# A change to a kernel

A Trainium2 kernel in raw Bass. Each change is traced through the code before it is run; then its result is given, and at the end why.

## The inputs

From the reference program:

~~~python
D_MODEL = 1024
BATCH = 1
SEQ = 512
DEPTH = 4
N_MIXERS = 3
EPS = 1e-6
N_POOL_LAYERS = (DEPTH + 2) // 3
N_GDN_LAYERS = (DEPTH + 1) // 3
N_MLA_LAYERS = DEPTH // 3
POOL_WIDTH = 2 * D_MODEL
POOL_WINDOWS = (2, 4, 8, 16)
POOL_GROUP = POOL_WIDTH // len(POOL_WINDOWS)
GDN_HEADS = 8
GDN_DK = 128
GDN_DV = 256
GDN_CONV = 4
GDN_CHUNK = 64
GDN_QK = GDN_HEADS * GDN_DK
GDN_V = GDN_HEADS * GDN_DV
GDN_CONV_CH = 2 * GDN_QK + GDN_V
GDN_IN = 2 * GDN_QK + 2 * GDN_V + 2 * GDN_HEADS
MLA_HEADS = 16
MLA_NOPE = 128
MLA_ROPE = 64
MLA_V = 128
MLA_Q_LORA = 768
MLA_KV_LORA = 512
MLA_QK = MLA_NOPE + MLA_ROPE
MLA_WIDTH = MLA_HEADS * MLA_V
MLA_IN = MLA_Q_LORA + MLA_KV_LORA + MLA_ROPE + MLA_WIDTH
ROPE_THETA = 10000.0
Q_BLOCK = 128
DEPTH_2 = 2
CHUNK = 64
QBLOCK = 128
MAX_STREAM_OFFSET = 4096
D_SSD = D_MODEL
SSD_HEADDIM = 64
SSD_HEADS = D_SSD // SSD_HEADDIM
SSD_GROUPS = 4
D_STATE = 128
SSD_CONV = 4
SSD_CHUNK = CHUNK
D_CONV = D_MODEL
CONF_KERNEL = 31
DIFF_HEADS = 8
def setup_inputs(seed=0):
    out = dict(first_inputs(seed))
    for name, value in second_inputs(seed + 1).items():
        if name != "x":
            out[name + "_2"] = value
    return out
def setup_inputs(seed=0):
    import zlib
    import numpy as np
    out = dict(_drawn_inputs(seed))
    spreads = {}
    factors = {'pool_scale': 3.197,
     'gdn_norm_g': 4.18,
     'mla_q_norm_g': 8.0,
     'mla_kv_norm_g': 8.0,
     'a_conv_b_2': 2.768,
     'a_d_skip_2': 2.899,
     'a_dw_b_2': 5.383,
     'a_ln_w_2': 4.267,
     'a_ln_b_2': 8.0,
     'c_q_norm_w_2': 5.064,
     'c_k_norm_w_2': 4.475,
     'c_lq1_2': 4.045,
     'c_lk1_2': 7.879,
     'c_lk2_2': 8.0,
     'c_subln_w_2': 3.91}
    for name, (base, spread) in spreads.items():
        noise = np.random.default_rng([zlib.crc32(name.encode()), seed]).standard_normal(out[name].shape)
        drawn = base * np.exp(spread * noise) if base else spread * noise
        out[name] = __import__('jax').numpy.asarray(drawn.astype(out[name].dtype))
    for name, factor in factors.items():
        out[name] = (out[name] * factor).astype(out[name].dtype)
    return out
~~~

## The kernel

This version passes the check below. Parts that the changes do not touch are left out, as marked.

~~~python
import math
from contextlib import ExitStack
import numpy as np
SEQ, D = 512, 1024
P = 128
KD = D // P
EPS = 1e-6
RING = 4
BANKS = 4
SLOT = 1024
DMA_SCRATCH = 1024
LO_PIECE = 256
# ... lines 13 to 26 left out
class Stream:
    def __init__(self, sections):
        self.sec = {}
        slots, banks, tiles, first, next_bank = [0] * RING, [0] * BANKS, 0, 0, 0
        for name, iters, items in sections:
            s = {"iters": iters, "items": items, "slots0": list(slots), "first": first,
                 "banks0": list(banks), "tiles0": tiles}
            first += iters * len(items)
# ... lines 35 to 64 left out
        pos, before = s["slot"][j]
# ... lines 66 to 70 left out
        b, before, _ = s["tile"][j][m]
        return s["banks0"][b] + before + i * s["per"][1][b]
    def tiles(self, sec, i, j, m):
        s = self.sec[sec]
        _, _, through = s["tile"][j][m]
        return None if through is None else s["tiles0"] + through + i * s["per"][2]
    def plan_ahead(self):
# ... lines 78 to 80 left out
        self.at_start, self.after = [], {x: [] for x in flat}
        for x in flat:
            q = self.pos(x[0], x[2])
            if q in held and (latest is None or flat.index(held[q]) > flat.index(latest)):
                latest = held[q]
            (self.at_start if latest is None else self.after[latest]).append(x)
# ... lines 87 to 96 left out
class Steps:
# ... lines 98 to 101 left out
    def done(self, name):
        self.n += 1
        assert self.counts.setdefault(name, self.n) == self.n, name
        self.counts["per turn"] = max(self.counts.get("per turn", 0), self.n)
        return self.sem, 1
    def of(self, name):
        return self.sem, self.counts.get(name, 1)
    def at(self, name, i=0, ago=0):
        per = self.counts.get("per turn", 1)
        return self.sem, self.counts.get(name, 1) + (i - ago + 1) * per
def program(nc, T, out, counts, layers):
# ... lines 113 to 121 left out
    for kind in layers:
        plan.append((kind, kinds.get(kind, 0)))
# ... lines 124 to 126 left out
    for n, (kind, _) in enumerate(plan):
        SECTIONS += [(f"{name}{n}", iters, items) for name, iters, items in SLOTS.get(kind, [])]
    W = Stream(SECTIONS)
    top = ExitStack()
    with top:
# ... lines 132 to 144 left out
        R = sb("R", [P, SEQ])
        Rt = sb("Rt", [P, SEQ])
        sq = sb("sq", [P, 2, SEQ])
        cst = sb("cst", [P, 2 * P])
        ident = cst[:, 0:P]
        ones = cst[:, P:2 * P]
# ... lines 151 to 155 left out
        def wbank(b):
            return psum[:, BANKS + b, :]
# ... lines 158 to 166 left out
        def load_slot(sp, sec, i, j):
# ... lines 168 to 172 left out
            src = T["weights"][s["first"] + j] if isinstance(i, int) and i == 0 and s["iters"] == 1 else \
                T["weights"][ds(i * len(s["items"]) + (s["first"] + j), 1)].rearrange("a p n -> p (a n)")
# ... lines 175 to 218 left out
        def product(pe, sec, i, j, m, hi, lo, waits=None, k0=0, k1=None, between=None, halves=False):
# ... lines 220 to 222 left out
            k1 = nk if k1 is None else k1
# ... lines 224 to 241 left out
        def tile_done(sec, i, j, m):
            n = W.tiles(sec, i, j, m)
            if n is None:
# ... lines 245 to 252 left out
        def loop(eng, n, body, first=False):
            if first:
                body(0, False)
            if n > 1:
                with eng.Fori(int(first), n - 1) as i:
# ... lines 258 to 302 left out
        def norm(n, gain, summed=False):
# ... lines 304 to 307 left out
            def tile_scalar(act, m):
# ... lines 309 to 311 left out
                if m >= 2:
                    act.wait_ge(*(ve.of(f"summed {max(1, m - 2)}") if summed else te.of(f"sum {m - 2}")))
                act.activation(sq[:, m % 2, :], xT[:, m, :], ACT.Square).then_inc(*ae.done(f"square {m}"))
# ... lines 315 to 327 left out
            def add_square(dve, k):
                if k:
                    dve.wait_ge(*ae.of(f"square {k}"))
                    if k > 1:
                        dve.wait_ge(*ve.of(f"summed {k - 1}"))
                    dve.tensor_tensor(Rt[:, :], sq[:, 0, :] if k == 1 else Rt[:, :], sq[:, k % 2, :], ALU.add)\
                       .then_inc(*ve.done(f"summed {k}"))
            def sum_squares(pe, k):
                emitted["tensor"] = k + 1
                pe.wait_ge(*ae.of(f"square {k}"))
                pe.matmul(wbank(0), ones, sq[:, k % 2, :], start=k == 0, stop=k == KD - 1).then_inc(*te.done(f"sum {k}"))
# ... lines 339 to 341 left out
            def scalar(act):
# ... lines 343 to 346 left out
                act.wait_ge(*te.of(f"sum {KD - 1}"))
# ... lines 348 to 350 left out
                act.activation(R[:, :], Rt[:, :], ACT.Exp, scale=-0.5).then_inc(*ae.done("R"))
            def first_product(pe, sec, i, j):
                first = emitted["tensor"]
                def between(k):
                    if not summed and k >= first:
# ... lines 356 to 360 left out
                if summed:
                    pe.wait_ge(*ve.of(f"summed {KD - 2}"))
                    pe.matmul(wbank(0), ones, Rt[:, :], start=True, stop=False)
                    pe.wait_ge(*ae.of(f"square {KD - 1}"))
                    pe.matmul(wbank(0), ones, sq[:, (KD - 1) % 2, :], start=False, stop=True)\
                      .then_inc(*te.done(f"sum {KD - 1}"))
            def vector(dve):
# ... lines 368 to 373 left out
                dve.wait_ge(*ae.of("R"))
            tails[n] = {"scalar": tile_scalar, "vector": tile_vector, "tensor": tile_tensor}
            return {"scalar": scalar, "vector": vector, "first product": first_product, "then": then}
        def behind(engine, eng, n, m):
            if engine in tails.get(n + 1, {}):
# ... lines 379 to 385 left out
        def merge(*parts):
            out = {"steps": {}}
            for e in ("sync", "gpsimd", "scalar", "vector", "tensor"):
# ... lines 389 to 391 left out
                ss = [s for p in parts for s in p.get("steps", {}).get(e, [])]
# ... lines 393 to 395 left out
        def pool_layer(n, l):
# ... lines 397 to 437 left out
            def tensor(pe):
# ... lines 439 to 444 left out
                for g in range(4):
                    for j in range(8):
                        if g == j == 0:
                            nv["first product"](pe, secs[0], 0, 0)
# ... lines 449 to 455 left out
            def vector(dve):
# ... lines 457 to 460 left out
                def take_u(g, m):
# ... lines 462 to 464 left out
                    dve.tensor_tensor(u[:, m, :], tile(secs[g], m, 0), R[:, :], ALU.mult).then_inc(*taken(secs[g], m, 0))
                def take_gate(g, m):
                    dve.wait_ge(*tile_done(secs[g], 0, 4 + m, 0))
                    dve.tensor_tensor(gate[:, m, :], tile(secs[g], 4 + m, 0), R[:, :], ALU.mult)\
# ... lines 469 to 562 left out
        def even_layer(n, l):
            S = f"even{n}"
            GROUPS, HG, H, TAPS, EARLY = 4, 4, 16, 31, 13
            PADU = TAPS - 1
# ... lines 567 to 569 left out
            ue = sb("e_ue", [P, 2, PADU + SEQ])
# ... lines 571 to 585 left out
            ecs = sb("e_ecs", [P, 2, SEQ])
            Dd = sb("e_D", [P, 2, SEQ])
# ... lines 588 to 593 left out
            conv31 = sb("e_c", [P, KD, SEQ])
            zs = sb("e_zs", [P, KD, SEQ])
            hn = [stg[:, k // 2, 2 + k % 2, :] for k in range(4)] + [ecs[:, k, :] for k in range(2)] + \
                [Dd[:, k, :] for k in range(2)]
            with ExitStack() as until_taps_end:
                area[0] = until_taps_end
                uk = sb("e_uk", [P, GROUPS, PADU + SEQ])
# ... lines 601 to 609 left out
            conv, dw = param("a_conv"), param("a_dw")
# ... lines 611 to 624 left out
            def done(j, m=0):
                return tile_done(S, 0, j, m)
# ... lines 627 to 644 left out
            def summed(dve, m):
                dve.wait_ge(*ae.of(f"squares {m}"))
# ... lines 647 to 658 left out
            def tail_scalar(act, m):
# ... lines 660 to 662 left out
                if m < KD - 1:
                    act.activation(pair[m % 3][:, 0, :], xT[:, m, :], ACT.Square, scale=math.sqrt(EPS))\
                       .then_inc(*ae.done(f"scaled {m}"))
                act.activation(pair[m % 3][:, 1, :], xT[:, m, :], ACT.Square, scale=g1[:, m:m + 1])\
                   .then_inc(*ae.done(f"squares {m}"))
# ... lines 668 to 670 left out
            def sums_tensor(pe):
                last = pair[(KD - 1) % 3]
                pe.wait_ge(*ve.of(f"summed {KD - 2}"))
                pe.matmul(wbank(1), ones, sums[:, 1, :], start=True, stop=False)
                pe.matmul(wbank(3), ones, sums[:, 0, :], start=True, stop=False)
                pe.wait_ge(*ae.of(f"squares {KD - 1}"))
                pe.matmul(wbank(1), ones, last[:, 1, :], start=False, stop=True)
                pe.wait_ge(*ve.of("scaled last"))
                pe.matmul(wbank(3), ones, last[:, 0, :], start=False, stop=True).then_inc(*te.done("norms"))
# ... lines 680 to 686 left out
            def norms_scalar(act):
# ... lines 688 to 690 left out
                act.activation(Rt[:, :], Rt[:, :], ACT.Exp, scale=-0.5).then_inc(*ae.done("R both"))
# ... lines 692 to 694 left out
            def first_norm(act):
                act.wait_ge(*te.of("norms"))
                act.activation(R[:, :], wbank(3), ACT.Ln, scale=1.0 / (D * EPS), bias=bias[:, 0:1])\
                   .then_inc(*ae.done("ln first"))
                act.wait_ge(*ae.of("ln first"))
                act.activation(R[:, :], R[:, :], ACT.Exp, scale=-0.5).then_inc(*ae.done("R first"))
            def norms_vector(dve):
# ... lines 702 to 709 left out
                dve.tensor_copy(Rt[:, :], wbank(1)).then_inc(*ve.done("second sum"))
                dve.wait_ge(*ve.of("second sum"))
# ... lines 712 to 717 left out
                dve.wait_ge(*ae.of("R both"))
# ... lines 719 to 728 left out
                dve.memset(ue[:, :, 0:PADU], 0.0).then_inc(*ve.done("pads of ue"))
                dve.memset(uk[:, :, 0:PADU], 0.0).then_inc(*ve.done("pads of uk"))
                dve.wait_ge(*ae.of("sigmoid 0"))
                dve.tensor_tensor(sg[:, 0, :], sg[:, 0, :], Rt[:, :], ALU.mult).then_inc(*ve.done("sigmoid R"))
                dve.wait_ge(*ve.of("sigmoid R"))
                dve.wait_ge(*ve.of("pads of uk"))
            def residual(dve, k0, k1):
                dve.wait_ge(*ae.of("R first"))
                dve.wait_ge(*ve.of(f"lo {KD - 1}"))
                for k in range(k0, k1):
                    dve.scalar_tensor_tensor(out=xT[:, k, :], in0=xT[:, k, :], scalar=g1[:, k:k + 1], in1=R[:, :],
                                             op0=ALU.mult, op1=ALU.mult).then_inc(*ve.done(f"x {k}"))
            def take_u(dve, c):
# ... lines 742 to 745 left out
                if c > 3 and x == 0:
                    dve.wait_ge(*ve.of(f"conv {c - 4}"))
                dst = uk[:, t, PADU:] if x else ue[:, t % 2, PADU:]
                dve.tensor_tensor(dst, bank(j), sg[:, x, :], ALU.mult).then_inc(*taken(S, j, 0))
            def tap(dve, c, k):
                odd = c % 2
                src = uk[:, c // 2, :] if odd else ue[:, c // 2 % 2, :]
                w, b = dw[:, 32 * c + k:32 * c + k + 1], dw[:, 32 * c + TAPS:32 * c + TAPS + 1]
                here = wbank(2) if odd else wbank(k % 2)
                if k == 0:
                    dve.wait_ge(*free(glu_at(c // 2, 2 * odd + 1)))
                    if c > 1:
                        dve.wait_ge(*ve.of(f"tap {c - 2} {EARLY - 1}" if odd else f"conv {c - 2}"))
                    dve.tensor_scalar(here, src[:, 0:SEQ], w, b, ALU.mult, ALU.add).then_inc(*ve.done(f"tap {c} 0"))
                elif k == 1 and not odd:
                    dve.tensor_scalar(here, src[:, 1:1 + SEQ], w, None, ALU.mult).then_inc(*ve.done(f"tap {c} 1"))
                else:
                    dve.wait_ge(*ve.of(f"tap {c} {k - 1 if odd else k - 2}"))
                    out, old = here, here
                    if k >= (EARLY - 1 if odd else TAPS - 1):
                        out = conv31[:, c, :]
                    if odd and k >= EARLY:
                        old = conv31[:, c, :]
                    dve.scalar_tensor_tensor(out=out, in0=src[:, k:k + SEQ], scalar=w, in1=old, op0=ALU.mult,
                                             op1=ALU.add).then_inc(*ve.done(f"tap {c} {k}"))
            def late_taps(dve, q0, q1):
                for q in range(q0, q1):
                    a, k = 1 + 4 * (q // (TAPS - EARLY)), EARLY + q % (TAPS - EARLY)
                    tap(dve, a, k)
                    tap(dve, a + 2, k)
            def glu_vector(dve, t, other):
                a, b = 2 * t, 2 * t + 1
                take_u(dve, a)
                for k in range(15):
                    tap(dve, a, k)
                    other()
                take_u(dve, b)
                for k in range(15, TAPS):
                    tap(dve, a, k)
                    if k - 15 < EARLY:
                        tap(dve, b, k - 15)
                    other()
                dve.wait_ge(*ve.of(f"tap {a} {TAPS - 1}"))
                dve.tensor_tensor(conv31[:, a, :], conv31[:, a, :], wbank(1), ALU.add).then_inc(*ve.done(f"conv {a}"))
# ... lines 790 to 810 left out
            def dt_vector(dve):
# ... lines 812 to 824 left out
                dve.tensor_scalar(is0, r, 0.0, None, ALU.is_equal).then_inc(*ve.done("is 0"))
                yield
                dve.wait_ge(*ve.of("is 0"))
# ... lines 828 to 892 left out
            def dt_tokens(pe):
                pe.wait_ge(*ae.of("ln first"))
# ... lines 895 to 898 left out
            def dt_sums(pe):
# ... lines 900 to 902 left out
                pe.matmul(wbank(3)[:, 128:192], ones, dts[:, 2, :], start=True, stop=True).then_inc(*te.done("cs"))
# ... lines 904 to 909 left out
            def first_tap(act, g, a):
# ... lines 911 to 914 left out
                act.activation(stg[:, g % 2, x, :], bank(j), ACT.Copy, scale=conv[:, 20 * g + 5 * x + 3:20 * g + 5 * x + 4])\
                   .then_inc(*ae.done(f"{g} tap 3 {x}"))
            def other_taps(dve, g, a):
                x, j = IN_X[a], in_at(g, a)
                for k in (2, 1, 0):
                    s = 3 - k
                    dve.wait_ge(*(ae.of(f"{g} tap 3 {x}") if k == 2 else ve.of(f"{g} tap {k + 1} {x}")))
                    op = dve.scalar_tensor_tensor(out=stg[:, g % 2, x, s:], in0=bank(j)[:, 0:SEQ - s],
                                                  scalar=conv[:, 20 * g + 5 * x + k:20 * g + 5 * x + k + 1],
                                                  in1=stg[:, g % 2, x, s:], op0=ALU.mult, op1=ALU.add)
                    op.then_inc(*(ve.done(f"{g} tap {k} {x}") if k else taken(S, j, 0)))
            def conv_silu(act, g, a):
                x = IN_X[a]
                act.wait_ge(*free(in_at(g, a)))
                act.activation(stg[:, g % 2, x, :], stg[:, g % 2, x, :], ACT.Silu,
                               bias=conv[:, 20 * g + 5 * x + 4:20 * g + 5 * x + 5]).then_inc(*ae.done(f"{g} silu {x}"))
# ... lines 931 to 936 left out
            def work_tensor(pe, i, more, early=None):
                b = i % 2
                pe.wait_ge(*ae.of(f"{i} silu 2"))
                pe.wait_ge(*(ve.of(f"{i - 1} y skip 1") if i else ve.of(f"tap 7 {EARLY - 1}")))
# ... lines 941 to 951 left out
                pe.wait_ge(*(ae.of(f"{i - 1} ln y") if i else ve.of("conv 6")))
                if i == GROUPS - 1:
                    pe.wait_ge(*ae.of("mean"))
# ... lines 955 to 987 left out
                for d in range(2):
                    pe.wait_ge(*ae.of(f"{i} y square {d}"))
                    pe.matmul(wbank(0), ones, ecs[:, d, :], start=d == 0, stop=d == 1).then_inc(*te.done(f"{i} y sum {d}"))
            def y_head(pe, i, h):
# ... lines 992 to 996 left out
                for c in range(NCH):
                    s = slice(c * P, (c + 1) * P)
                    if c:
                        pe.matmul(wbank(b)[r, s], HS[:, c - 1, hc], ecs[:, h % 2, s], start=True, stop=False)
                    last = pe.matmul(wbank(b)[r, s], xd[:, c, hc], Dd[:, h % 2, s], start=c == 0, stop=True)
                last.then_inc(*te.done(f"{i} y {h}"))
            def work_scalar(act, i, between):
# ... lines 1004 to 1006 left out
                for h in range(HG):
# ... lines 1008 to 1010 left out
                    act.activation(ecs[:, h % 2, :], wbank(h % 2), ACT.Exp).then_inc(*ae.done(f"{i} exp cs {h}"))
                    for c in range(NCH):
                        s = slice(c * P, (c + 1) * P)
                        last = act.activation(Dd[:, h % 2, s], wbank(h % 2)[:, s], ACT.Relu, scale=-1.0,
# ... lines 1015 to 1017 left out
                    act.activation(Dd[:, h % 2, :], Dd[:, h % 2, :], ACT.Exp, scale=-1.0)\
                       .then_inc(*ae.done(f"{i} exp d {h}"))
                    between(1 + h)
                for d in range(2):
                    act.wait_ge(*ve.of(f"{i} y z {d}"))
                    act.activation(ecs[:, d, :], yf[:, d, :], ACT.Square).then_inc(*ae.done(f"{i} y square {d}"))
                act.wait_ge(*te.of(f"{i} y sum 1"))
# ... lines 1025 to 1035 left out
            def work_vector(dve, i, between):
# ... lines 1037 to 1047 left out
                        dve.tensor_tensor(dst[:, 2 * h:2 * h + 2, :].rearrange("p c (h v) -> p c h v", h=HG),
                                          wbank(h).rearrange("p (c h v) -> p c h v", c=2, h=HG), c, ALU.mult)\
                           .then_inc(*ve.done(f"{i} {name} {h}"))
                between(0)
                dve.wait_ge(*te.of(f"{i} state 0"))
                dve.tensor_copy(HS[:, 0, :], wbank(2)[:, 0:2 * P]).then_inc(*ve.done(f"{i} state 0"))
                between(1)
                for c in (1, 2):
                    dve.wait_ge(*ve.of(f"{i} state {c - 1}"))
                    e = ecl[:, csc, c:c + 1].rearrange("p h a -> p (h a)").unsqueeze(2).to_broadcast([P, HG, 64])
                    dve.tensor_tensor(HS[:, c, :].rearrange("p (h v) -> p h v", h=HG),
                                      HS[:, c - 1, :].rearrange("p (h v) -> p h v", h=HG), e, ALU.mult)\
                       .then_inc(*ve.done(f"{i} decayed {c}"))
                    dve.wait_ge(*ve.of(f"{i} decayed {c}"))
                    dve.wait_ge(*te.of(f"{i} state {c}"))
                    dve.tensor_tensor(HS[:, c, :], HS[:, c, :], wbank(2 + c % 2)[:, 0:2 * P], ALU.add)\
                       .then_inc(*ve.done(f"{i} state {c}"))
                between(2)
                for h in range(HG):
                    dve.wait_ge(*ae.of(f"{i} exp cs {h}"))
                    dve.tensor_tensor(ecs[:, h % 2, :], ecs[:, h % 2, :], stg[:, b, 3, :], ALU.mult)\
                       .then_inc(*ve.done(f"{i} C exp cs {h}"))
                    dve.wait_ge(*ae.of(f"{i} exp d {h}"))
                    dve.tensor_tensor(Dd[:, h % 2, :], Dd[:, h % 2, :],
                                      cbm[:, :, :].rearrange("p c n -> p (c n)"), ALU.mult).then_inc(*ve.done(f"{i} M {h}"))
                    between(3 + h)
                for d in range(2):
                    dve.wait_ge(*te.of(f"{i} y 3"))
                    dve.scalar_tensor_tensor(out=yf[:, d, :], in0=stg[:, b, d, :], scalar=dskip[:, 2 * i + d:2 * i + d + 1],
                                             in1=wbank(2 + d), op0=ALU.mult, op1=ALU.add)\
                       .then_inc(*ve.done(f"{i} y skip {d}"))
                for d in range(2):
                    dve.wait_ge(*ve.of(f"{i} y skip {d}"))
                    dve.wait_ge(*free(in_at(i, 4 + d)))
                    dve.tensor_tensor(yf[:, d, :], yf[:, d, :], gp[:, b, d, :], ALU.mult).then_inc(*ve.done(f"{i} y z {d}"))
                between(7)
                for d in range(2):
                    dve.wait_ge(*ae.of(f"{i} 1/rms y"))
                    dve.scalar_tensor_tensor(out=yf[:, d, :], in0=yf[:, d, :], scalar=snw[:, 2 * i + d:2 * i + d + 1],
                                             in1=Rt[:, :], op0=ALU.mult, op1=ALU.mult).then_inc(*ve.done(f"{i} y {d}"))
                hi, lo = y_rows(i)
                between(8)
                for d in range(2):
                    dve.wait_ge(*ae.of(f"{i} y hi {d}"))
                    dve.tensor_tensor(lo[d], yf[:, d, :], hi[d].bitcast(F32), ALU.subtract)\
# ... lines 1093 to 1118 stand in the diff
            def ln_silu(act, k):
                act.wait_ge(*ve.of(f"normed {k}"))
                act.activation(conv31[:, k, :], conv31[:, k, :], ACT.Silu, scale=lnw[:, k:k + 1], bias=lnb[:, k:k + 1])\
                   .then_inc(*ae.done(f"silu {k}"))
            def yb_rows(k):
                return (xh[:, k, :], xl[:, k, :]) if k < 6 else (yh[:, k - 4, :], yl[:, k - 4, :])
            def ln_hi(act, k):
                act.wait_ge(*ve.of(f"y {k}"))
                act.wait_ge(*done(in_at(3, 5) if k < 6 else OUTA + 7))
                act.activation(yb_rows(k)[0], conv31[:, k, :], ACT.Copy).then_inc(*ae.done(f"yb hi {k}"))
            def ln_centered(dve, k):
                dve.wait_ge(*ae.of("mean"))
                dve.tensor_tensor(conv31[:, k, :], conv31[:, k, :], R[:, :], ALU.subtract)\
                   .then_inc(*ve.done(f"centered {k}"))
            def ln_normed(dve, k):
                dve.wait_ge(*ae.of("1/std"))
                dve.tensor_tensor(conv31[:, k, :], conv31[:, k, :], R[:, :], ALU.mult).then_inc(*ve.done(f"normed {k}"))
            def ln_y(dve, k):
                dve.wait_ge(*ae.of(f"silu {k}"))
                dve.wait_ge(*free(glu_at(k // 2, 4 + k % 2)))
                dve.tensor_tensor(conv31[:, k, :], conv31[:, k, :], zs[:, k, :], ALU.mult).then_inc(*ve.done(f"y {k}"))
            def ln_lo(dve, k):
                dve.wait_ge(*ae.of(f"yb hi {k}"))
                dve.tensor_tensor(yb_rows(k)[1], conv31[:, k, :], yb_rows(k)[0].bitcast(F32), ALU.subtract)\
                   .then_inc(*ve.done(f"yb lo {k}"))
            def tensor(pe):
                raw_tensor(pe)
                lo_ready_k = [ve.of(f"lo {k}") for k in range(KD)]
                for k in range(KD):
                    product(pe, S, 0, glu_at(0, 2), 0, xh, xl, lo_ready_k, k, k + 1)
                    product(pe, S, 0, glu_at(0, 3), 0, xh, xl, None, k, k + 1)
                for t in range(GROUPS):
                    for j in range(6):
                        if t or j > 3:
                            product(pe, S, 0, glu_at(t, j), 0, xh, xl)
                        if (t, j) == (1, 5):
                            product(pe, S, 0, DT, 0, xh, xl)
                        if (t, j) == (2, 0):
                            dt_tokens(pe)
                        if (t, j) == (2, 5):
                            dt_sums(pe)
                        if (t, j) == (3, 3):
                            dt_rows(pe)
                for a in range(6):
# ... lines 1163 to 1179 left out
                for i in range(GROUPS - 1):
# ... lines 1181 to 1186 left out
                work_tensor(pe, GROUPS - 1, lambda count: fill(rest, count), lambda: ln_var(pe))
                for _ in rest:
                    pass
                for m in range(KD):
                    product(pe, S, 0, OUTB + m, 0, xh, xl, [ve.of(f"yb lo {k}") for k in range(6)])
                end = [[yb_rows(k)[a] for k in (6, 7)] + y_rows(3)[a] for a in range(2)]
                for m in range(KD):
                    product(pe, *out3_at(m), *end, [ve.of(f"yb lo {k}") for k in (6, 7)] +
                            [ve.of(f"3 y lo {k}") for k in range(2)])
                    behind("tensor", pe, n, m)
            def scalar(act):
                act.dma_start(mU[:, :], T["gdn_masks"][:, 0:P]).then_inc(mask_in, 16)
                norms_scalar(act)
                for t in range(GROUPS):
                    for x in range(2):
                        glu_scalar(act, t, x)
                        if (t, x) == (2, 0):
                            dt_scalar(act, 1)
                        if (t, x) == (2, 1):
                            dt_scalar(act, 2)
                        if (t, x) == (3, 0):
                            dt_scalar(act, 3)
                    gate_scalar(act, t)
                    if t == 0:
                        first_norm(act)
                    if t == 1:
                        hi_after(act, S, 0, DT, True)
                        dt_scalar(act, 0)
                for a in range(6):
                    hi_after(act, S, 0, in_at(0, a), True)
                    if a < 4:
                        first_tap(act, 0, a)
                    if 0 < a < 5:
                        conv_silu(act, 0, a - 1)
                    if a >= 4:
                        z_silu(act, 0, a - 4)
                def turn(i):
                    def between(p):
                        if 1 <= p <= 4:
                            hi_after(act, S, 0, in_at(i + 1, p - 1), True)
                            first_tap(act, i + 1, p - 1)
                        if p == 4:
                            for a in range(4):
                                conv_silu(act, i + 1, a)
# ... lines 1231 to 1236 stand in the diff
                for i in range(GROUPS - 1):
                    turn(i)
                def last_between(p):
                    if p == 0:
                        ln_scalar(act, 1)
                    for m in {1: (0, 1), 2: (2,), 3: (3, 4), 4: (5,), 5: (6,)}.get(p, ()):
                        hi_after(act, S, 0, OUTA + m, True)
                    for k in {2: range(4), 4: range(4, KD)}.get(p, ()):
                        ln_silu(act, k)
# ... lines 1246 to 1252 stand in the diff
                    ln_hi(act, k)
                for m in range(KD):
                    hi_after(act, S, 0, OUTB + m, True)
                for m in range(KD):
                    behind("scalar", act, n, m)
                    if m % 2:
                        hi_after(act, S, 0, OUT3 + m // 2, True)
            def vector(dve):
                norms_vector(dve)
                small_work = dt_vector(dve)
                for t in range(GROUPS):
                    glu_vector(dve, t, (lambda: next(small_work, None)) if t >= 2 else (lambda: None))
                    if t == 1:
                        residual(dve, 0, KD)
                for _ in small_work:
                    pass
                for a in range(4):
                    other_taps(dve, 0, a)
                def turn(i):
                    def between(p):
                        if 3 <= p <= 6:
                            other_taps(dve, i + 1, p - 3)
# ... lines 1275 to 1288 stand in the diff
                        for k in {3: range(4), 4: (4, 5), 5: (6, 7)}.get(p, ()):
                            ln_normed(dve, k)
                        if p > 3:
                            ln_y(dve, 2 * p - 8)
                            ln_y(dve, 2 * p - 7)
                        if p > 5:
                            ln_lo(dve, 2 * p - 12)
                            ln_lo(dve, 2 * p - 11)
                        add_tile(dve, S, 0, OUTA + p - 1, 0, p - 1)
                    if p == 7:
                        for k in (6, 7):
                            ln_y(dve, k)
                        for k in (2, 3):
                            ln_lo(dve, k)
                        add_tile(dve, S, 0, OUTA + 6, 0, 6)
                    if p == 8:
                        for k in (4, 5):
                            ln_lo(dve, k)
                work_vector(dve, GROUPS - 1, last_between)
                add_tile(dve, S, 0, OUTA + 7, 0, 7)
                for k in (6, 7):
                    ln_lo(dve, k)
                for m in range(KD):
                    add_tile(dve, S, 0, OUTB + m, 0, m)
                for m in range(KD):
                    behind("vector", dve, n, m)
                    add_tile(dve, *out3_at(m), m)
            def sync(sp):
                load_slots(S)(sp)
            def gpsimd(pool):
                split_slots(S)(pool)
            tails[n] = {"scalar": tail_scalar, "vector": tail_vector}
            x_ready.append([tile_taken(*out3_at(m)) for m in range(KD)])
            return {"sync": sync, "gpsimd": gpsimd, "scalar": scalar, "tensor": tensor, "vector": vector}
        def gdn_layer(n, l):
            S = f"gdn{n}"
            nv = norm(n, param("norm_g1"), True)
            H, DV, BA = 8, 256, 0
            pre = sb("pre", [P, 4, 3 + SEQ])
            gs = sb("gs", [P, 2, SEQ])
            kb = sb("g_k", [P, 2, SEQ])
            qv = sb("g_qv", [P, 3, SEQ])
            kdec = sb("kdec", [P, NCH, P])
            kkc = sb("kkc", [P, NCH, P])
            vb = sb("vb", [P, NCH, DV])
# ... lines 1334 to 1360 left out
            qsq, ksq, ro = sq[:, 0, :], sq[:, 1, :], Rt[:, :]
            conv = param("gdn_conv")
# ... lines 1363 to 1370 left out
            halves = {i: [(h, x) for h, x in GDN_OUTS.get(i, [])] for i in range(H)}
# ... lines 1372 to 1381 left out
            def done(j, m=0):
                return tile_done(S, 0, j, m)
# ... lines 1384 to 1397 left out
            def gate_vector(dve):
# ... lines 1399 to 1403 left out
                dve.tensor_tensor(zrow[:, :], bank(BA)[0:16, :], R[0:16, :], ALU.mult).then_inc(*taken(S, BA, 0))
# ... lines 1405 to 1422 left out
                dve.tensor_scalar(is0, r, 0.0, None, ALU.is_equal).then_inc(*ve.done("is 0"))
                dve.wait_ge(*ve.of("is 0"))
# ... lines 1425 to 1488 left out
            def g_sums(pe):
# ... lines 1490 to 1493 left out
                pe.matmul(wbank(0)[:, 96:128], ones, gts[:, 2, :], start=True, stop=True).then_inc(*te.done("G"))
# ... lines 1495 to 1500 left out
            def take_in(dve, x, i):
                j = in_at(i, x)
                dve.wait_ge(*done(j))
                dve.tensor_tensor(pre[:, x, 3:], bank(j), R[:, :], ALU.mult).then_inc(*taken(S, j, 0))
            def take_z(dve, i, d):
                j = z_at(i, d)
                dve.wait_ge(*done(j))
                dve.tensor_tensor(gs[:, d, :], bank(j), R[:, :], ALU.mult).then_inc(*taken(S, j, 0))
            def tap(dve, x, i, k):
                w = conv[:, 16 * i + 4 * x + k:16 * i + 4 * x + k + 1]
                dst = stream(x, i)
                if k == 0:
                    dve.wait_ge(*free(in_at(i, x)))
                    dve.tensor_scalar(dst, pre[:, x, 0:SEQ], w, None, ALU.mult).then_inc(*ve.done(f"{i} tap 0 {x}"))
                else:
                    dve.wait_ge(*ve.of(f"{i} tap {k - 1} {x}"))
                    dve.scalar_tensor_tensor(out=dst, in0=pre[:, x, k:k + SEQ], scalar=w, in1=dst, op0=ALU.mult,
                                             op1=ALU.add).then_inc(*ve.done(f"{i} tap {k} {x}"))
            def take_and_taps(dve, x, i):
                take_in(dve, x, i)
                yield
                for k in range(4):
                    tap(dve, x, i, k)
# ... lines 1524 to 1537 left out
            def silu(act, x, i):
                act.wait_ge(*ve.of(f"{i} tap 3 {x}"))
# ... lines 1540 to 1543 left out
            def q_square(act, i):
# ... lines 1545 to 1547 left out
                act.activation(qsq, stream(QQ, i), ACT.Square, scale=math.sqrt(DV * 128 * EPS))\
                   .then_inc(*ae.done(f"{i} q square"))
            def work_tensor(pe, i, more):
# ... lines 1551 to 1560 left out
                def quarters(b, left, right, name):
                    for c in range(NCH):
                        out = wbank(b)[LO, c * 64:(c + 1) * 64]
                        if right is None:
# ... lines 1565 to 1661 left out
                pe.matmul(wbank(1), ones, osq[:, 0, :], start=True, stop=True).then_inc(*te.done(f"{i} o sum"))
            def work_scalar(act, i):
# ... lines 1664 to 1671 left out
                for c in range(NCH):
                    last = act.activation(ksq[:, c * P:(c + 1) * P], wbank(0)[:, c * P:(c + 1) * P], ACT.Square,
                                          accum_out=ssk[:, c:c + 1])
                last.then_inc(*ae.done(f"{i} k squares"))
# ... lines 1676 to 1680 left out
                act.wait_ge(*ae.of(f"{i} k squares"))
# ... lines 1682 to 1714 left out
                for d in range(2):
                    act.activation(osq[:, d, :], wbank(2 + d), ACT.Square).then_inc(*ae.done(f"{i} o square {d}"))
                if i < H - 1:
                    q_square(act, i + 1)
                act.wait_ge(*te.of(f"{i} o sum"))
# ... lines 1720 to 1724 left out
            def work_vector(dve, i, fill, y_before):
# ... lines 1726 to 1732 left out
                dve.wait_ge(*ae.of(f"{i} k squares"))
# ... lines 1734 to 1826 left out
                dve.wait_ge(*ae.of(f"{i} q square"))
                dve.wait_ge(*ae.of(f"{i} o square 0"))
                dve.tensor_tensor(osq[:, 0, :], osq[:, 0, :], qsq, ALU.add).then_inc(*ve.done(f"{i} o half summed"))
                dve.wait_ge(*ve.of(f"{i} o half summed"))
                dve.wait_ge(*ae.of(f"{i} o square 1"))
# ... lines 1832 to 1873 left out
            def tensor(pe):
                nv["first product"](pe, S, 0, BA)
# ... lines 1876 to 1902 left out
                for i in range(H):
                    rest = pieces(i)
                    counts_of = dict(zip(SITES, PIECES.get(i, PIECES_BETWEEN)))
# ... lines 1906 to 1927 left out
            def vector(dve):
# ... lines 1929 to 1931 left out
                tap(dve, K, 0, 0)
                next(gates)
                for k in range(1, 4):
                    tap(dve, K, 0, k)
# ... lines 1936 to 1938 left out
                for k in range(4):
                    tap(dve, QQ, 0, k)
                dve.wait_ge(masks_in, 16)
                for i in range(H):
                    taking = behind_vector(dve, i)
                    takes = TAKES.get(i, TAKES_BETWEEN)
                    def fill(site):
                        for _ in range(takes.get(site, 0)):
# ... lines 1947 to 1988 left out
        def mla_layer(n, l):
# ... lines 1990 to 2019 left out
            xr, xt = sq[:, 0, :], sq[:, 1, :]
# ... lines 2021 to 2025 left out
            off_q = [sum(range(t + 1)) * P for t in range(NCH)]
            off_k = [sum(NCH - u for u in range(t)) * P for t in range(NCH)]
            FRONT, BEHIND = MLA_FRONT, MLA_BEHIND
            IN0 = CKV + 1 + CQ
            first, k_at, v_at, q_at, g_at, out_at = [], [IN0], {0: IN0 + 1}, [IN0 + 5], [IN0 + 3], {}
            j = IN0 + 8
            for i in range(PAIRS):
                first.append(j)
# ... lines 2034 to 2058 left out
            def c_take(dve, t):
                dve.wait_ge(*tile_done(S, 0, c_slot(t), 0))
                dve.tensor_tensor(c[t], tile(S, c_slot(t), 0), R[:, :], ALU.mult).then_inc(*taken(S, c_slot(t), 0))
# ... lines 2062 to 2071 left out
            def c_vector(dve):
# ... lines 2073 to 2082 left out
                dve.tensor_tensor(krx, tile(S, CKV, 0), R[:, :], ALU.mult).then_inc(*taken(S, CKV, 0))
# ... lines 2084 to 2103 left out
            def c_square(act, t):
                if t >= 2:
                    act.wait_ge(*tb.at(f"sum {t - 2}"))
                act.wait_ge(*free(c_slot(t)))
                act.activation(sq[:, t % 2, :], c[t], ACT.Square).then_inc(*ab.done(f"square {t}"))
            def c_factor(act, q):
                t = CKV + CQ - 1 if q else CKV - 1
                act.wait_ge(*tb.at(f"sum {t}"))
# ... lines 2112 to 2146 left out
            def c_sum(pe, t):
                q = t >= CKV
                pe.wait_ge(*ab.at(f"square {t}"))
                pe.matmul(wbank(int(q)), ones, sq[:, t % 2, :], start=t in (0, CKV), stop=t in (CKV - 1, CKV + CQ - 1))\
                  .then_inc(*tb.done(f"sum {t}"))
            def c_tensor(pe):
                nv["first product"](pe, S, 0, 0)
# ... lines 2154 to 2250 left out
            def gate_take(dve, i, x):
                dve.wait_ge(*tile_done(S, 0, g_at[i] + x, 0))
                dve.tensor_tensor(gs[:, x, :], tile(S, g_at[i] + x, 0), R[:, :], ALU.mult).then_inc(*taken(S, g_at[i] + x, 0))
# ... lines 2254 to 2327 left out
            def work_scalar(act, i):
                for x in range(2 * NCH):
# ... lines 2330 to 2334 left out
                    if x == 5 and i:
                        used(act, first[i])
                if i in FRONT:
                    used(act, first[i] + 1)
                elif i:
                    v_evac(act, i, range(NCH))
                    used(act, first[i] + 1)
# ... lines 2342 to 2351 left out
            def work_vector(dve, i):
# ... lines 2353 to 2358 left out
                def normalize(x):
# ... lines 2360 to 2362 left out
                    dve.reciprocal(ri[:, x:x + 1], rs[:, x:x + 1]).then_inc(*ve.done(f"{i} 1/sum {x}"))
                    dve.wait_ge(*ve.of(f"{i} 1/sum {x}"))
# ... lines 2365 to 2447 left out
        def odd_layer(n, l):
# ... lines 2449 to 2486 left out
            off_q = [sum(range(t + 1)) * P for t in range(NCH)]
            off_k = [sum(NCH - u for u in range(t)) * P for t in range(NCH)]
# ... lines 2489 to 2501 left out
            def take(dve, j, dst):
                dve.wait_ge(*tile_done(S, 0, j, 0))
                dve.tensor_tensor(dst, tile(S, j, 0), R[:, :], ALU.mult).then_inc(*taken(S, j, 0))
# ... lines 2505 to 2526 left out
            def tables_tensor(pe):
                pe.wait_ge(*vbs.at("lq lk"))
                pe.matmul(wbank(3)[:, 0:2], ones[0:64, :], lam[0:64, 0:2], start=True, stop=True)\
                  .then_inc(*tb.done("lam"))
            def prep_bank(i, step):
                return wbank(3) if i else wbank({"sum 0": 1, "sum 1": 2, "sums q": 3, "turn 0": 1, "turn 1": 2,
                                                 "turn 2": 3, "turn 3": 1}[step])
            def k_sum(pe, i, x):
                pe.wait_ge(*ae.of(f"{i} square {x}"))
# ... lines 2536 to 2539 left out
                pe.matmul(prep_bank(i, f"sum {x}"), halves, rr[:, x, :], start=True, stop=True)\
                  .then_inc(*te.done(f"{i} sum {x}"))
            def q_sums(pe, i):
                pe.wait_ge(*ae.of(f"{i} square 3"))
# ... lines 2544 to 2560 left out
            def square(act, i, x):
# ... lines 2562 to 2564 left out
                act.activation(rr[:, x, :], xq[:, x, :], ACT.Square).then_inc(*ae.done(f"{i} square {x}"))
            def ln_k(act, i, x):
                act.wait_ge(*te.of(f"{i} sum {x}"))
                if i:
                    act.wait_ge(*ve.of(f"{i - 1} normed {x}"))
                act.activation(rk[:, x, :], prep_bank(i, f"sum {x}"), ACT.Ln, scale=1.0 / 64, bias=bias[:, 0:1])\
# ... lines 2571 to 2584 left out
            def cos(dve, i, x):
                if x < 2:
                    dve.wait_ge(*te.of(f"{i} sum {x}"))
# ... lines 2588 to 2591 left out
            def sin(dve, i, x):
                dve.wait_ge(*te.of(f"{i} turned {x}"))
                dve.wait_ge(*ae.of(f"{i} square {x}"))
# ... lines 2595 to 2737 left out
            def work_scalar(act, i):
                last_turn = i == PAIRS - 1
                first = turn_at(i)
# ... lines 2741 to 2746 left out
                def o_squares(hd):
                    act.wait_ge(*ae.of(f"{i} o copy {hd}"))
                    for t in range(NCH):
                        act.activation(sq[:, hd, t * P:(t + 1) * P], ot[:, hd, t, :], ACT.Square,
                                       accum_out=oss[:, hd * NCH + t:hd * NCH + t + 1])\
                           .then_inc(*ae.done(f"{i} o square {hd} {t}"))
                for x, (hd, t, m) in enumerate(X):
# ... lines 2754 to 2758 left out
                    if x in (4, 8, 12):
                        hi_after(act, S, 0, first + x // 4 - 1, True)
                    if x in (6, 10) and not last_turn:
                        square(act, i + 1, (x - 6) // 4)
                hi_after(act, S, 0, first + 3, True)
# ... lines 2764 to 2771 left out
                else:
# ... lines 2773 to 2775 left out
                    hi_after(act, S, 0, first + 4, True)
                    square(act, i + 1, 2)
# ... lines 2778 to 2780 left out
                    hi_after(act, S, 0, first + 5, True)
                    square(act, i + 1, 3)
                    ln_q(act, i + 1)
                act.wait_ge(*ae.of(f"{i} o square 1 3"))
# ... lines 2785 to 2791 left out
                for j in ((36, 37, 38, 39) if last_turn else (first + 6, first + 7)):
# ... lines 2793 to 2797 left out
            def work_vector(dve, i):
# ... lines 2799 to 2803 left out
                def normalize(x):
# ... lines 2805 to 2808 left out
                    dve.reciprocal(ri[:, x:x + 1], rs[:, x:x + 1]).then_inc(*ve.done(f"{i} 1/sum {x}"))
                    dve.wait_ge(*ve.of(f"{i} 1/sum {x}"))
# ... lines 2811 to 2813 left out
                    else:
                        dve.tensor_scalar(ri[:, x:x + 1], ri[:, x:x + 1], lam[:, 6:7], None, ALU.mult)\
                           .then_inc(*ve.done(f"{i} lam/sum {x}"))
                        dve.wait_ge(*ve.of(f"{i} lam/sum {x}"))
# ... lines 2818 to 2906 left out
            def tensor(pe):
                nv["first product"](pe, S, 0, 0)
# ... lines 2909 to 2928 left out
            def scalar(act):
                hi_after(act, S, 0, 0, True)
                square(act, 0, 0)
                hi_after(act, S, 0, 1, True)
                square(act, 0, 1)
# ... lines 2934 to 2937 left out
                square(act, 0, 2)
                square(act, 0, 3)
# ... lines 2940 to 2992 left out
        def credit(eng, engine):
            for st in stages:
                for s in st.get("steps", {}).get(engine, []):
                    eng.sem_inc(s.sem, s.counts.get("per turn", 1))
# ... lines 2997 to 3052 left out
def gdn_order():
    order = [("ba",), ("K", 0), ("Q", 0), ("V0", 0)]
    for i in range(8):
        order += [("V1", i)] + ([("K", i + 1), ("Q", i + 1)] if i < 7 else []) + [("z", i, 0), ("z", i, 1)]
        order += [("out", h, x) for h, x in GDN_OUTS.get(i, [])]
        order += [("V0", i + 1)] if i < 7 else []
    return order + [("end", x) for x in range(4)]
SLOTS = {
    "pool": [("pool_g0_", 1, [(8, 1)] * 8 + [(4, 2)] * 2)] +
            [(f"pool_g{g}_", 1, [(8, 1)] * 8 + [(4, 2)] * 6) for g in (1, 2, 3)] + [("pool_g4_", 1, [(4, 2)] * 4)],
    "gdn": [("gdn", 1, [{"out": (2, 4), "end": (4, 2)}.get(slot[0], (8, 1)) for slot in gdn_order()])],
# ... lines 3064 to 3166 left out
def lay_out_weights(layers, A):
    seen, slots = {}, []
    for kind in layers:
        l = seen[kind] = seen.get(kind, -1) + 1
        shapes = [s for _, iters, items in SLOTS.get(kind, []) for _ in range(iters) for s in items]
# ... lines 3172 to 3231 left out
def constants():
    p, x = np.arange(P)[:, None], np.arange(P)[None, :]
    c = {"identity": p == x, "ones": p + x >= 0, "upper": x >= p, "-strict lower": -1.0 * (x < p),
# ... lines 3235 to 3246 left out
    return {"odd_masks": np.concatenate([m.astype(np.float32) for m in odd_masks], axis=1),
            "mla_masks": np.where(x > p, NEG, 0.0).astype(np.float32),
            "consts": np.concatenate([c[k].astype(np.float32) for k in ("identity", "ones")], axis=1),
# ... lines 3250 to 3268 left out
~~~

## The check

Each version is built for the chip and then run in the instruction-level simulator with its race detector on. The run must end, and the outputs must be finite and agree with the reference within bounds. A version can fail by a data race, a semaphore race, a deadlock, NaN or inf, wrong values, a read of memory that it has not written, or a refusal by the build. The simulator fills memory that was never written with NaN and refuses most reads of bytes that still belong to an earlier tile.

## Change 1, to the kernel above

~~~diff
--- before.py
+++ after.py
@@ -1093,26 +1093,37 @@
                        .then_inc(*ve.done(f"{i} y lo {d}"))
             def ln_mean(pe):
                 pe.wait_ge(*ae.of(f"{GROUPS - 2} ln y"))
-                pe.wait_ge(*ve.of(f"tap 7 {TAPS - 1}"))
-                for k in range(KD):
-                    last = pe.matmul(wbank(0), ones, conv31[:, k, :], start=k == 0, stop=k == KD - 1)
-                last.then_inc(*te.done("mean"))
+                pe.wait_ge(*ve.of("conv sum 6"))
+                pe.matmul(wbank(0), ones, R[:, :], start=True, stop=True).then_inc(*te.done("mean"))
+            def square_at(k):
+                return (sq, ue[:, :, 0:SEQ], ecs, Dd)[k // 2][:, k % 2, :]
+            def conv_sum(dve, x):
+                a, b = ((0, 1), (None, 2), (None, 3), (None, 4), (None, 6), (None, 5), (None, 7))[x]
+                dve.wait_ge(*(ve.of(f"conv sum {x - 1}") if x else ae.of("R first")))
+                for c in (a, b):
+                    if c is not None:
+                        dve.wait_ge(*ve.of(f"tap {c} {TAPS - 1}" if c % 2 else f"conv {c}"))
+                dve.tensor_tensor(R[:, :], R[:, :] if x else conv31[:, a, :], conv31[:, b, :], ALU.add)\
+                   .then_inc(*ve.done(f"conv sum {x}"))
+            def square_sum(dve, a, b):
+                if b == a + 1:
+                    dve.wait_ge(*ae.of(f"square {b}"))
+                else:
+                    dve.wait_ge(*ve.of(f"squares {b} {b + 1}"))
+                dve.tensor_tensor(square_at(a), square_at(a), square_at(b), ALU.add).then_inc(*ve.done(f"squares {a} {b}"))
             def ln_var(pe):
-                for k in range(KD):
-                    pe.wait_ge(*ae.of(f"square {k}"))
-                    pe.matmul(wbank(1), ones, sq[:, k % 2, :], start=k == 0, stop=k == KD - 1)\
-                      .then_inc(*te.done(f"sum {k}"))
+                for a in (0, 4):
+                    pe.wait_ge(*ve.of(f"squares {a} {a + 2}"))
+                    pe.matmul(wbank(1), ones, square_at(a), start=a == 0, stop=a == 4).then_inc(*te.done(f"sum {a}"))
             def ln_scalar(act, part):
                 if part == 0:
                     act.wait_ge(*te.of("mean"))
                     act.activation(R[:, :], wbank(0), ACT.Copy, scale=1.0 / D).then_inc(*ae.done("mean"))
                 if part == 1:
                     for k in range(KD):
-                        if k >= 2:
-                            act.wait_ge(*te.of(f"sum {k - 2}"))
                         act.wait_ge(*ve.of(f"centered {k}"))
-                        act.activation(sq[:, k % 2, :], conv31[:, k, :], ACT.Square).then_inc(*ae.done(f"square {k}"))
-                    act.wait_ge(*te.of(f"sum {KD - 1}"))
+                        act.activation(square_at(k), conv31[:, k, :], ACT.Square).then_inc(*ae.done(f"square {k}"))
+                    act.wait_ge(*te.of("sum 4"))
                     act.activation(R[:, :], wbank(1), ACT.Ln, scale=1.0 / D, bias=bias[:, 3:4]).then_inc(*ae.done("ln"))
                     act.wait_ge(*ae.of("ln"))
                     act.activation(R[:, :], R[:, :], ACT.Exp, scale=-0.5).then_inc(*ae.done("1/std"))
@@ -1231,6 +1242,8 @@
                         if p == 5:
                             hi_after(act, S, 0, in_at(i + 1, 4), True)
                     work_scalar(act, i, between)
+                    if i == GROUPS - 2:
+                        ln_scalar(act, 0)
                     z_silu(act, i + 1, 0)
                     hi_after(act, S, 0, in_at(i + 1, 5), True)
                     z_silu(act, i + 1, 1)
@@ -1246,7 +1259,6 @@
                     if 3 <= p <= 5:
                         for k in (2 * p - 6, 2 * p - 5):
                             ln_hi(act, k)
-                ln_scalar(act, 0)
                 work_scalar(act, GROUPS - 1, last_between)
                 hi_after(act, S, 0, OUTA + 7, True)
                 for k in (6, 7):
@@ -1275,14 +1287,26 @@
                         first, count = {0: (0, 1), 1: (1, 1), 2: (2, 1), 3: (3, 1), 4: (4, 2), 5: (6, 1), 6: (7, 2),
                                         7: (9, 3)}.get(p, (0, 0))
                         late_taps(dve, 12 * i + first, 12 * i + first + count)
+                        if i == GROUPS - 2:
+                            for x in {0: (0,), 1: (1,), 2: (2,), 3: (3,), 4: (4,), 7: (5, 6)}.get(p, ()):
+                                conv_sum(dve, x)
                     work_vector(dve, i, between)
                 for i in range(GROUPS - 1):
                     turn(i)
                 def last_between(p):
                     if p == 0:
-                        for k in range(KD):
+                        for k in range(4):
+                            ln_centered(dve, k)
+                        square_sum(dve, 0, 1)
+                    if p == 1:
+                        for k in (4, 5):
+                            ln_centered(dve, k)
+                        square_sum(dve, 2, 3)
+                        for k in (6, 7):
                             ln_centered(dve, k)
                     if p == 2:
+                        for a, b in ((0, 2), (4, 5), (6, 7), (4, 6)):
+                            square_sum(dve, a, b)
                         for m in range(2):
                             add_tile(dve, S, 0, OUTA + m, 0, m)
                     if 3 <= p <= 6:
~~~

### Trace

1. Hunks in order.
 - `ln_mean` becomes one matmul of `R` into `wbank(0)`, behind `ve.of("conv sum 6")`.
 - `square_at` spreads eight squares over `sq`, `ue[:, :, 0:SEQ]`, `ecs` and `Dd`.
 - `conv_sum` accumulates conv31 into `R` on Vector; `square_sum` adds squares pairwise on Vector.
 - `ln_var` shrinks from eight matmuls to two into `wbank(1)`, named "sum 0" and "sum 4"; `ln_scalar` part 1 loses its `sum k-2` waits and ends on "sum 4".
 - ACT's `ln_scalar(act, 0)` moves from after all turns to inside turn 2, before `z_silu(act, 3, 0)`.
 - Vector's turn 2 gains conv sums at p = 0, 1, 2, 3, 4 and two at 7.
 - `last_between` spreads centering over p = 0, 1 and puts square sums at p = 0, 1, 2.

2. Is every conv31 row complete when added? The pairs for x = 0..6 are (0,1), 2, 3, 4, 6, 5, 7: each row once. Even rows wait on `conv c`, made in `glu_vector` before the turns. For odd rows `late_taps` uses q in 0..35: q < 18 gives a = 1 with 3, q >= 18 gives 5 with 7. Turn 0 covers 0..11, turn 1 covers 12..23 (q = 17 ends taps 1 and 3), turn 2 covers 24..35. At turn 2, p = 7, first 9 count 3 gives q = 33, 34, 35; q = 35 issues tap 5 30 and tap 7 30. The call to `conv_sum` stands after `late_taps` in that branch, so x = 5 and 6 wait on increments already issued. No Vector wait here points forward.

3. May `R` be overwritten at turn 2, p = 0? The printed readers of the first norm are `residual`, on Vector at t == 1, before the turns; the x = 0 instruction waits on `tap 1 30`, a later count of Vector's own semaphore. The x = 0 instruction waits on "R first" from ACT and reads conv31, so it initialises `R`. Each later x waits on `conv sum {x-1}`, which the Vector page's warning on same-engine read-after-write demands. The printed use of the y rms is `Rt`, not `R`; the lines producing "ln y" (1025 to 1035) are left out.

4. Can ACT overwrite `R` too early? Part 0 waits on te "mean", which comes after PE read `R`, which came after conv sum 6. The mean becomes sum/D as before, since ones times the row sum sums over partitions. The operands are a [128,128] stationary and a 512-column moving tensor into one bank; `start=True` opens the group. The PSUM guard on `wbank(0)` remains `2 ln y`.

5. Does ACT hang by waiting for "mean" before `z_silu(act, 3, 0)`? PE needs `2 ln y`, given inside `work_scalar(2)`, before the new call. It needs conv sum 6, issued at Vector's p = 7, which precedes Vector's wait on `2 1/rms y`; before that Vector waits on `2 y z`, whose inputs come from group 2's heads. The ACT work put behind the wait is `z_silu(3, ...)` and `hi_after` of in_at(3,5). That would matter only if PE, ahead of `ln_mean`, issued a product needing the slot or bank these release. in_at(3,4) and in_at(3,5) take banks released by Vector's `other_taps(3, ...)` at p = 3..6, if four banks rotate. The call site of `ln_mean` is left out (1163 to 1186), so that edge cannot be closed fully.

6. Squares: who last touched the new destinations? `ue` was last read by tap 6, on Vector, before the turns; ACT's square 2 waits on `centered 2`, a later count of the same in-order semaphore. `ecs` was read by PE's `2 y sum`, and ACT waits on `te.of(f"{i} y sum 1")` in work 2. `Dd` was read by `2 y 3`; ACT waited on `2 y z`, after `2 y skip`, which waits on that. `uk` lives in the scope that ends with the taps, but `ue` is allocated before that scope. The slice 0:512 of 542 columns is inside.

7. Do the group-3 heads overwrite `ecs` and `Dd` while squares are still read? ACT calls `ln_scalar(act, 1)` at p == 0, and the printed later between sites in the head loop are `1 + h`. It does not pass until "sum 4". PE's sum 4 waits on `squares 4 6`, after Vector read `Dd` and `ecs`, and itself reads `ecs[:, 0]`. `exp cs 0` then writes. This orders all three engines.

8. Square sums by hand. (0,1): waits on square 1; square 0 is earlier on ACT. (2,3): waits on square 3. (0,2): b is not a+1, so it waits on `squares 2 3`, which also covers the earlier `squares 0 1`. (4,5) waits on square 5, (6,7) on square 7, (4,6) on `squares 6 7`, covering `squares 4 5`. The waits of `ln_var` are `squares 0 2` and `squares 4 6`: both names exist. The matmuls are start at a = 0, stop at a = 4; the total covers all eight.

9. A cycle through the last group? Vector: p = 0 centers 0..3 and waits on square 1; then it waits on te `3 state 0`; p = 1 centers 4..7; then come states 1 and 2; p = 2 makes the sums that `ln_var` needs. ACT sits in p = 0 until sum 4. So the question is whether PE calls `early` (ln_var) before the state matmuls. If so, PE waits on `squares 0 2` while Vector waits on `3 state 0`: a hang. The call lies in lines 955 to 987, left out. The states use `wbank(2)` and `wbank(3)`, while ln_var needs `wbank(1)`, which the head broadcasts use; both positions fit the banks. Nothing printed places it before the states.

10. Does a state matmul need ACT work held behind p = 0? The printed ACT work of the heads feeds only `y_head`; state evacuation and decay are on Vector. Only three lines of `work_scalar` are hidden before its head loop. No printed edge closes a cycle.

11. `R` again in part 1: `Ln` writes it after sum 4, which depends on `squares 4 6`, issued after `centered 7` on Vector. All centering reads are over. `ln_normed` waits on "1/std". Removing the `sum k-2` waits is covered because the eight squares have eight distinct places.

12. Operands: the new adds are Vector tensor_tensor with both inputs in SBUF at partition 0, so the different-quadrant hang does not arise. No space is added.

13. Weighing: no printed race, missing name, lost row or unwritten read was found. The riskiest new access is the reuse of `ecs` and `Dd`, closed by `act.wait_ge(*te.of("sum 4"))`. The remaining danger is a hang if hidden PE lines put `ln_var` before the states or a dependent product before `ln_mean`. The forecast is a pass, with a hang as the main alternative.

Verdict before the run: it passes the check (chance of passing: 75 in 100).

### Result

The version passed the check.

## Why change 1 passed

A near version failed with a data race:

~~~text
RaceCondition: Single-core race (core 0)
READ(e_c) without proper synchronization with prior op WRITE(e_c) which is DVE instruction #2096, but this READ is only synchronized with DVE instructions through #2095.
[cut]
~~~

From that version to this one:

~~~diff
--- before.py
+++ after.py
@@ -1101,4 +1101,7 @@
                 a, b = ((0, 1), (None, 2), (None, 3), (None, 4), (None, 6), (None, 5), (None, 7))[x]
                 dve.wait_ge(*(ve.of(f"conv sum {x - 1}") if x else ae.of("R first")))
+                for c in (a, b):
+                    if c is not None:
+                        dve.wait_ge(*ve.of(f"tap {c} {TAPS - 1}" if c % 2 else f"conv {c}"))
                 dve.tensor_tensor(R[:, :], R[:, :] if x else conv31[:, a, :], conv31[:, b, :], ALU.add)\
                    .then_inc(*ve.done(f"conv sum {x}"))
~~~

The place most easily broken is Vector's turn 2 at p = 7. There `late_taps` ends with q = 35, which issues `tap 5 30` and then `tap 7 30`, and `conv_sum` x = 5 follows at once and reads row 5 of conv31. The wait on `conv sum 4` is far older. `tap 7 30` waits for `tap 7 29`, so without more the queue is known complete only through the instruction just before `tap 5 30`.

That fits the message: a read of `e_c` (conv31) after DVE instruction #2096, synchronised only through #2095. Likely #2096 is `tap 5 30` and #2095 is `tap 7 29`; the message does not name the pair. The added `dve.wait_ge(*ve.of(f"tap {c} {TAPS - 1}" if c % 2 else f"conv {c}"))` makes x = 5 wait for `tap 5 30`. For x = 6 it names `tap 7 30`, which the wait on `conv sum 5`, a later count of the same semaphore, already covers.

The deciding rule is in the Trainium skill's VectorE page: program order and the DRAIN do not make a same-engine read-after-write safe. That page also measured that one intervening Vector operation removed the stale read, and `tap 7 30` stands between here. Harm on a chip from the near version is therefore unclear and not run.

The trace in hindsight. One clause of step 5 is false: Vector does not wait on `2 y z` before p = 7. It issues `2 y z`, after waiting on `2 y 3` from PE, and ACT is the printed waiter. The order that step 5 draws from it still holds. Step 2 is true but incomplete: it proves that each row is issued in time, with `tap 5 30` and `tap 7 30` ahead of x = 5 and 6, and it says that these wait, but it uses this only to show that no wait points forward and never quotes the wait line that makes the rows complete. Step 3 applies the same-engine read-after-write rule only to `conv sum {x-1}`, not to conv31. Step 13 then names `ecs` and `Dd` as riskiest, while the near version broke on conv31. Steps 5, 9 and 10 leaned on left-out lines of PE and ACT; the pass settles that their order neither hangs nor races in the simulator.

To carry over. When a Vector sum is moved to directly behind the Vector operations that produce its inputs, check that a wait on the semaphore count of each input's last write or on a later count of it (or on another engine's count given behind such a wait), or an explicit drain, stands before the sum, and not only a wait on an older partial sum of its own.
